# A change to a kernel

A Trainium2 kernel in Tile. Each change is traced through the code before it is run; then its result is given, and at the end why.

## The inputs

From the reference program:

~~~python
D_MODEL = 1024
BATCH = 1
SEQ = 2048
DEPTH = 1
ATTN_HEADS = 4
ATTN_HEAD_DIM = 64
ATTN_V_DIM = 2 * ATTN_HEAD_DIM
ATTN_WIDTH = ATTN_HEADS * ATTN_V_DIM
QK_COLS = ATTN_HEADS * 2 * ATTN_HEAD_DIM
Q_BLOCK = 128
CONV_CHANNELS = D_MODEL // 2
CONV_WIDTH = 31
N_BRANCHES = 2
IN_COLS = 2 * QK_COLS + ATTN_WIDTH + 2 * CONV_CHANNELS + N_BRANCHES * D_MODEL
N_GROUPS = 4
EXPERTS_PER_GROUP = 8
N_EXPERTS = N_GROUPS * EXPERTS_PER_GROUP
EXPERT_FF = D_MODEL // 2
TOP_K = 2
MOE_BLOCK = 128
PLE_DIM = 256
EPS = 1e-6
kernel_name = "hybrid_diffattn_conformer_hmoe_block"
~~~

The reference program's inputs, by name, type and shape:

~~~text
x: float32 [1, 2048, 1024]
p: float32 [1, 1, 2048, 256]
norm_mix: float32 [1, 1024]
w_in: float32 [1, 1024, 4608]
b_conv_in: float32 [1, 1024]
b_gate: float32 [1, 2048]
q_norm: float32 [1, 2, 64]
k_norm: float32 [1, 2, 64]
lambda_q1: float32 [1, 64]
lambda_k1: float32 [1, 64]
lambda_q2: float32 [1, 64]
lambda_k2: float32 [1, 64]
subln: float32 [1, 128]
w_attn_out: float32 [1, 512, 1024]
conv_w: float32 [1, 31, 512]
conv_b: float32 [1, 512]
conv_ln_g: float32 [1, 512]
conv_ln_b: float32 [1, 512]
w_conv_out: float32 [1, 512, 1024]
b_conv_out: float32 [1, 1024]
w_o: float32 [1, 1024, 1024]
norm_ffn: float32 [1, 1024]
w_router_group: float32 [1, 1024, 4]
b_router_group: float32 [1, 4]
w_router_expert: float32 [1, 1024, 32]
b_router_expert: float32 [1, 32]
w1: float32 [1, 32, 1024, 512]
w3: float32 [1, 32, 1024, 512]
w2: float32 [1, 32, 512, 1024]
norm_ple: float32 [1, 1024]
w_ple_gate: float32 [1, 1024, 1024]
b_ple_gate: float32 [1, 1024]
w_ple_proj: float32 [1, 256, 1024]
~~~

## The kernel

This version passes the check below. Parts that the changes do not touch are left out, as marked.

~~~python
import math
from contextlib import ExitStack
import numpy as np
import concourse.bass as bass
import concourse.tile as tile
from concourse import mybir
F32 = mybir.dt.float32
F32R = mybir.dt.float32r
BF16 = mybir.dt.bfloat16
I32 = mybir.dt.int32
AF = mybir.ActivationFunctionType
ALU = mybir.AluOpType
AX = mybir.AxisListType
PSUM = bass.MemoryType.PSUM
DRAM = bass.MemoryType.DRAM
P = 128
S = 2048
D = 1024
NT = S // P
NK = D // P
H = 4
HD = 64
C = 512
CW = 31
EPS = 1e-6
LAM_INIT = 0.8 - 0.6 * math.exp(0.0)
NE = 32
NG = 4
EPG = 8
FF = 512
HALF = 1024
HT = HALF // P
NSTAT = 2 * NE
NBLK = NSTAT + 48
PADS = 64
PV = {}
# ... lines 37 to 43 left out
NPV = _o
def f32(ap):
    return ap.bitcast(F32)
class K:
    def __init__(self, tc, A, out, stop=None):
        self.tc, self.nc, self.A, self.out = tc, tc.nc, A, out
        self.stop = stop
    def split(self, hi, lo, x, lo_eng=None):
        nc = self.nc
        nc.scalar.activation(hi, x, AF.Copy)
        (lo_eng or nc.vector).tensor_tensor(lo, x, f32(hi), ALU.subtract)
    def mm3(self, ps, lh, ll, rh, rl, start, stop):
        nc = self.nc
        nc.tensor.matmul(ps, lh, rh, start=start, stop=False)
        nc.tensor.matmul(ps, lh, rl, start=False, stop=False)
        nc.tensor.matmul(ps, ll, rh, start=False, stop=stop)
    def pv(self, name, j=0, n=1):
        a = PV[name][0] + j
        return self.pvt[:, a : a + n]
    def build(self):
        tc, nc = self.tc, self.nc
        with ExitStack() as ctx:
            cp = ctx.enter_context(tc.tile_pool(name="const", bufs=1))
            self.dr = ctx.enter_context(tc.tile_pool(name="scratch", bufs=1, space=DRAM))
            self.consts(cp)
            dr = self.dr
            self.QH = dr.tile([H, P, S], F32R, name="QH")
            self.QL = dr.tile([H, P, S], F32R, name="QL")
            self.KH = dr.tile([H, P, S], F32R, name="KH")
            self.KL = dr.tile([H, P, S], F32R, name="KL")
            self.V = dr.tile([H, P, NT, 2, P], F32R, name="V")
            self.G = dr.tile([16, P, S], F32, name="G")
            self.AT = dr.tile([4, P, S], F32, name="AT")
            self.HD = dr.tile([S, D], F32, name="HD")
            self.T = dr.tile([S + PADS, D], F32, name="T")
            self.Y = dr.tile([2 * (S + PADS), D], F32, name="Y")
            self.ctx = ctx
            self.CT = dr.tile([4, P, S], F32, name="CT")
# ... lines 82 to 85 left out
    def keep(self):
        cp = self.ctx.enter_context(self.tc.tile_pool(name="keep", bufs=1))
        self.L = cp.tile([P, NT, NG + NE], F32, name="L")
        self.wt = cp.tile([P, NT, 2], F32, name="wt")
        self.dst = cp.tile([P, NBLK], I32, name="dst")
        self.idx = cp.tile([P, NBLK], I32, name="idx")
        self.cnt = cp.tile([1, NE], I32, name="cnt")
        self.nov = cp.tile([1, NE], I32, name="nov")
        self.ovb = cp.tile([1, NE], I32, name="ovb")
    def consts(self, cp):
        nc, A = self.nc, self.A
        self.pvt = cp.tile([P, NPV], F32, name="pvt")
        nc.sync.dma_start(self.pvt, A["pv"])
        self.bc = cp.tile([P, 36 + 4 * HD], F32, name="bc")
        nc.sync.dma_start(self.bc, A["bc"])
        self.tokm = cp.tile([P, 2 * NT + 1], F32, name="tokm")
        nc.sync.dma_start(self.tokm, A["tokm"])
        cst = cp.tile([P, 4, P], F32, name="cst")
        nc.sync.dma_start(cst, A["cst"])
        self.ident = cst[:, 0, :]
        self.maskb = cp.tile([P, P], BF16, name="maskb")
        nc.vector.tensor_copy(self.maskb, cst[:, 1, :])
        self.identb = cp.tile([P, P], BF16, name="identb")
        nc.vector.tensor_copy(self.identb, cst[:, 0, :])
        self.trib = cp.tile([P, P], BF16, name="trib")
        nc.vector.tensor_copy(self.trib, cst[:, 2, :])
        self.iota = cst[:, 3, :]
        self.onesb = cp.tile([P, P], BF16, name="onesb")
        nc.vector.memset(self.onesb, 1.0)
        self.ones1 = cp.tile([P, 1], F32, name="ones1")
        nc.vector.memset(self.ones1, 1.0)
        self.eps = cp.tile([P, 1], F32, name="eps")
        nc.vector.memset(self.eps, EPS)
        self.qg8 = cp.tile([P, 1], F32, name="qg8")
        nc.vector.tensor_scalar_mul(self.qg8, self.pv("qg"), 1.0 / math.sqrt(HD))
        self.zero = cp.tile([P, P], F32, name="zero")
        nc.vector.memset(self.zero, 0.0)
    def rstd(self, pool, ss, shape, n, tag, bufs=None):
        nc = self.nc
        std = pool.tile(shape, F32, name=tag + "_std", tag=tag + "_std", bufs=bufs)
        nc.scalar.activation(std, ss, AF.Sqrt, bias=self.eps, scale=1.0 / n)
        nc.vector.reciprocal(std, std)
        return std
    def mix(self):
        tc, nc, A = self.tc, self.nc, self.A
        with ExitStack() as ctx:
            up = ctx.enter_context(tc.tile_pool(name="u", bufs=1))
            wp = ctx.enter_context(tc.tile_pool(name="w", bufs=4))
            sp = ctx.enter_context(tc.tile_pool(name="sp", bufs=2))
            cvp = ctx.enter_context(tc.tile_pool(name="cv", bufs=1))
            pp = ctx.enter_context(tc.tile_pool(name="pp", bufs=4, space=PSUM))
            px = ctx.enter_context(tc.tile_pool(name="px", bufs=4, space=PSUM))
            self.up, self.sp, self.pp, self.px, self.cvp = up, sp, pp, px, cvp
            self.avg512 = cvp.tile([P, P], F32, name="avg512")
            nc.vector.memset(self.avg512, 1.0 / C)
            self.halo = cvp.tile([P, 4, CW - 1], F32, name="halo")
            def weights(src, cols):
                hs, ls = [], []
                for q in range(2):
                    raw = wp.tile([P, 4, 384], F32, name="wraw", tag="wraw", bufs=2)[:, :, :cols]
                    nc.sync.dma_start(raw, src[q])
                    wh = wp.tile([P, 4, 384], F32R, name="wh", tag="wh")[:, :, :cols]
                    wl = wp.tile([P, 4, 384], F32R, name="wl", tag="wl")[:, :, :cols]
                    self.split(wh, wl, raw)
                    hs += [wh[:, i, :] for i in range(4)]
                    ls += [wl[:, i, :] for i in range(4)]
                return hs, ls
# ... lines 153 to 156 left out
            def fetch(st):
                kind, _, j = st
                if kind == "head":
                    return weights(A["wqkv"][j], 384)
                return weights(A["wcg"][j + (4 if kind == "gate" else 0)], 256)
            u, stats, w, self.taps = None, None, None, []
            for i, st in enumerate(steps):
                kind, hf, j = st
                t0 = hf * HALF
                if kind == "conv" and j == 0:
                    u = self.mix_u(t0)
                    co = cvp.tile([P, 4, HALF], F32, name="co", tag="co")
# ... lines 169 to 176 left out
    def pump(self, n):
        for f in self.taps[:n]:
            f()
        self.taps = self.taps[n:]
    def mix_u(self, t0):
        nc, A, sp, px = self.nc, self.A, self.sp, self.px
        uh = [self.up.tile([P, HALF], F32R, name=f"uh{k}", tag=f"uh{k}") for k in range(NK)]
        ul = [self.up.tile([P, HALF], F32R, name=f"ul{k}", tag=f"ul{k}") for k in range(NK)]
        for n in range(2):
            ss = sp.tile([P, 4], F32, name="ss", tag="ss")
            a = t0 + n * 512
            for t in range(4):
                xt = sp.tile([P, D], F32, name="xt", tag="xt")
# ... lines 190 to 192 left out
            R = px.tile([P, 512], F32, name="R", tag="px")
# ... lines 194 to 198 left out
            for k in range(NK):
                xT = sp.tile([P, 512], F32, name="xT", tag="xT")
# ... lines 201 to 204 left out
    def channel_major(self, w, u, c, n):
        ps = self.pp.tile([P, 512], F32, name="ps", tag="ps")
        cs, ns = slice(c * P, (c + 1) * P), slice(n * 512, (n + 1) * 512)
        for k in range(NK):
            self.mm3(ps, w[0][k][:, cs], w[1][k][:, cs], u[0][k][:, ns], u[1][k][:, ns], k == 0, k == NK - 1)
        return ps
    def mix_conv(self, j, t0, w, u, co):
        nc, sp = self.nc, self.sp
        cb = sp.tile([P, CW - 1 + HALF], F32, name="cb", tag="cb", bufs=3)
# ... lines 214 to 217 left out
        for n in range(2):
            pg = self.channel_major(w, u, 1, n)
            pa = self.channel_major(w, u, 0, n)
            sg = sp.tile([P, 512], F32, name="sg", tag="sg", bufs=3)
# ... lines 222 to 228 left out
        def tap(i):
            wi = self.pvt[:, cw + i : cw + i + 1]
            if i == 0:
                nc.vector.tensor_scalar(acc, cb[:, 0:HALF], wi, self.pv("conv_b", j), ALU.mult, ALU.add)
            else:
                nc.vector.scalar_tensor_tensor(acc, cb[:, i : i + HALF], wi, acc, ALU.mult, ALU.add)
        self.taps += [lambda i=i: tap(i) for i in range(CW)]
        self.pump(8)
    def mix_gate(self, j, t0, w, u):
        nc, sp = self.nc, self.sp
        for c in range(2):
            for n in range(2):
                ps = self.channel_major(w, u, c, n)
                sg = sp.tile([P, 512], F32, name="sg", tag="sg", bufs=3)
                nc.scalar.activation(sg, ps, AF.Sigmoid, bias=self.pv("b_gate", 2 * j + c))
                nc.scalar.dma_start(self.G[2 * j + c, :, t0 + n * 512 : t0 + (n + 1) * 512], sg)
                self.pump(2)
    def mix_head(self, h, t0, w, u):
        nc, sp, px = self.nc, self.sp, self.px
        (wh, wl), (uh, ul) = w, u
        for g in range(2):
            qk = sp.tile([P, 4, 256], F32, name="qk", tag="qk")
            ss = sp.tile([P, 4, 4], F32, name="qkss", tag="qkss")
            vt = sp.tile([P, 4, 2, P], F32R, name="vt", tag="vt")
            for i in range(4):
                ps = self.pp.tile([P, 512], F32, name="ps", tag="ps")[:, :384]
                ts = slice((g * 4 + i) * P, (g * 4 + i + 1) * P)
                for k in range(NK):
                    self.mm3(ps, uh[k][:, ts], ul[k][:, ts], wh[k], wl[k], k == 0, k == NK - 1)
                nc.scalar.copy(qk[:, i, :], ps[:, :256])
                sq = sp.tile([P, 256], F32, name="sq", tag="sq")
                nc.scalar.activation(sq, ps[:, :256], AF.Square)
# ... lines 261 to 263 left out
                self.pump(2)
            i0 = t0 // P + g * 4
            nc.scalar.dma_start(f32(self.V[h, :, i0 : i0 + 4]), f32(vt))
            r = self.rstd(sp, ss, [P, 4, 4], HD, "qk")
            tq = px.tile([P, 512], F32, name="tq", tag="px")
            tk = px.tile([P, 512], F32, name="tk", tag="px")
            for i in range(4):
                qn = sp.tile([P, 256], F32, name="qn", tag="qn")
# ... lines 272 to 276 left out
                )
                nc.tensor.transpose(tq[:, i * P : (i + 1) * P], qn[:, :P], self.ident)
                nc.tensor.transpose(tk[:, i * P : (i + 1) * P], qn[:, P:], self.ident)
            cs = slice(t0 + g * 512, t0 + (g + 1) * 512)
            for ps, gain, DH, DL in ((tq, self.qg8, self.QH, self.QL), (tk, self.pv("kg"), self.KH, self.KL)):
                hi = sp.tile([P, 512], F32R, name="qhi", tag="qhi")
                lo = sp.tile([P, 512], F32R, name="qlo", tag="qlo")
# ... lines 284 to 287 left out
    def mix_ln(self, co, t0):
        nc, sp, px = self.nc, self.sp, self.px
        for n in range(2):
            s = slice(n * 512, (n + 1) * 512)
            pm = px.tile([P, 512], F32, name="pm", tag="px")
            for j in range(4):
                nc.tensor.matmul(pm, self.avg512, co[:, j, s], start=j == 0, stop=j == 3)
            pvar = px.tile([P, 512], F32, name="pvar", tag="px")
            for j in range(4):
                nc.vector.tensor_tensor(co[:, j, s], co[:, j, s], pm, ALU.subtract)
                sq = sp.tile([P, 512], F32, name="lnsq", tag="sg", bufs=3)
                nc.scalar.activation(sq, co[:, j, s], AF.Square)
                nc.tensor.matmul(pvar, self.avg512, sq, start=j == 0, stop=j == 3)
            r = self.rstd(sp, pvar, [P, 512], 1.0, "ln", 1)
            for j in range(4):
                y = sp.tile([P, 512], F32, name="lny", tag="sg", bufs=3)
                nc.vector.tensor_tensor(y, co[:, j, s], r, ALU.mult)
                nc.scalar.activation(y, y, AF.Silu, bias=self.pv("ln_b", j), scale=self.pv("ln_g", j))
                nc.scalar.dma_start(self.CT[j, :, t0 + n * 512 : t0 + (n + 1) * 512], y)
    def attn(self):
        tc, nc = self.tc, self.nc
        with ExitStack() as ctx:
            kp = ctx.enter_context(tc.tile_pool(name="kv", bufs=2))
            ap = ctx.enter_context(tc.tile_pool(name="ap", bufs=4))
            sp = ctx.enter_context(tc.tile_pool(name="asp", bufs=2))
            pS = ctx.enter_context(tc.tile_pool(name="pS", bufs=2, space=PSUM))
            pT = ctx.enter_context(tc.tile_pool(name="pT", bufs=2, space=PSUM))
            pO = ctx.enter_context(tc.tile_pool(name="pO", bufs=1, space=PSUM))
            self.ap_, self.asp, self.pS, self.pT, self.pO = ap, sp, pS, pT, pO
            neglam = sp.tile([P, 1], F32, name="neglam", bufs=1)
            pr = sp.tile([P, 2, HD], F32, name="lampr", bufs=1)
            lam2 = sp.tile([P, 2], F32, name="lam2", bufs=1)
# ... lines 320 to 326 left out
            sub8 = sp.tile([P, 1], F32, name="sub8", bufs=1)
            nc.vector.tensor_scalar_mul(sub8, self.pv("subln"), 1.0 - LAM_INIT)
            todo = None
            for h in range(H):
                Kt = kp.tile([P, 2, S], F32R, name="Kt", tag="K")
                Vt = kp.tile([P, NT, 2, P], F32R, name="Vt", tag="V")
                for m in range(2):
                    ms = slice(m * HD, (m + 1) * HD)
                    nc.sync.dma_start(f32(Kt[:HD, m, :]), f32(self.KH[h, ms, :]))
                    nc.sync.dma_start(f32(Kt[HD:, m, :]), f32(self.KL[h, ms, :]))
                nc.sync.dma_start(f32(Vt), f32(self.V[h]))
                O = sp.tile([P, S], F32, name="O", tag="O")
                pst = pO.tile([P, NT], F32, name="pst", tag="st")
                for hf in range(2):
                    Qt = kp.tile([P, 4, HALF], F32R, name="Qt", tag="Q")
# ... lines 342 to 346 left out
                    for g in range(4):
                        probs = self.attn_probs(hf * 4 + g, g * 256, Qt, Kt)
                        if todo:
                            todo()
                        todo = lambda h=h, g=hf * 4 + g, probs=probs, Vt=Vt, O=O, pst=pst: (
                            self.attn_out(g, probs, Vt, O, pst), g == 7 and self.attn_norm(h, O, pst, sub8))
            todo()
    def attn_norm(self, h, O, pst, sub8):
        nc = self.nc
        r = self.rstd(self.asp, pst, [P, NT], P, "sub")
        for g in range(4):
            R = self.pT.tile([P, 512], F32, name="aR", tag="tp")
            for i in range(4):
                t = g * 4 + i
                nc.tensor.matmul(
                    R[:, i * P : (i + 1) * P], r[:, t : t + 1].to_broadcast([P, P]), self.ident, start=i == 0, stop=i == 3
                )
            o = O[:, g * 512 : (g + 1) * 512]
            nc.vector.scalar_tensor_tensor(o, o, sub8, R, ALU.mult, ALU.mult)
        nc.scalar.dma_start(self.AT[h], O)
    def attn_probs(self, g, q0, Qt, Kt):
        nc, sp = self.nc, self.asp
        nch = (2 * g + 4) // 4
        nm = sp.tile([P, 2, 2, 4], F32, name="nm", tag="nm")
        sums = sp.tile([P, 2, 2, 4], F32, name="sums", tag="sums")
        ps_ = []
        for qi in range(2):
            i = 2 * g + qi
            pr = self.ap_.tile([P, 2, S], F32, name="pr", tag="pr")
            ps_.append(pr)
            for c in range(nch):
                w = min(4, i + 1 - 4 * c) * P
                n = max(w, 256)
                sc = self.pS.tile([P, 2, 512], F32, name="sc", tag="sc")
                qs = slice(q0 + qi * P, q0 + (qi + 1) * P)
                for m in range(2):
                    ks = Kt[:, m, c * 512 : c * 512 + n]
                    last = c == nch - 1
                    nc.tensor.matmul(sc[:, m, :n], Qt[:, 2 * m, qs], ks, start=True, stop=False)
                    nc.tensor.matmul(sc[:, m, :n], Qt[:, 2 * m + 1, qs], ks, start=False, stop=not last)
                    if last:
                        nc.tensor.matmul(sc[:, m, w - P : w], self.identb, self.maskb, start=False, stop=True)
                nc.vector.tensor_reduce(nm[:, qi, :, c], sc[:, :, :w], AX.X, ALU.max, negate=True)
                for m in range(2):
# ... lines 391 to 394 left out
        s = sp.tile([P, 2, 2, 4], F32, name="s", tag="s")
        tot = sp.tile([P, 2, 2], F32, name="tot", tag="tot")
        if nch > 1:
            f = sp.tile([P, 2, 2, 4], F32, name="f", tag="f")
# ... lines 399 to 410 left out
        for qi in range(2):
            i = 2 * g + qi
            for c in range(nch):
                cs = slice(c * 512, c * 512 + min(4, i + 1 - 4 * c) * P)
                p0, p1 = ps_[qi][:, 0, cs], ps_[qi][:, 1, cs]
                if c % 2:
# ... lines 417 to 419 left out
                nc.vector.scalar_tensor_tensor(p0, p0, s[:, qi, 0, c : c + 1], p1, ALU.mult, ALU.add)
        return ps_
    def attn_out(self, g, ps_, Vt, O, pst):
        nc, sp = self.nc, self.asp
        po = self.pO.tile([P, 256], F32, name="po", tag="po")
        for b in range(g + 1):
            tp = self.pT.tile([P, 2, 256], F32, name="tp", tag="tp")
            for j in range(2):
                for qi in range(2):
                    kt = 2 * b + j
                    src = ps_[qi][:, 0, kt * P : (kt + 1) * P] if kt <= 2 * g + qi else self.zero
                    nc.tensor.transpose(tp[:, j, qi * P : (qi + 1) * P], src, self.ident)
            ah = sp.tile([P, 2, 256], F32R, name="ah", tag="ah", bufs=3)
            al = sp.tile([P, 2, 256], F32R, name="al", tag="al", bufs=3)
            self.split(ah, al, tp)
            for j in range(2):
                kt = 2 * b + j
                self.mm3(po, Vt[:, kt, 0, :], Vt[:, kt, 1, :], ah[:, j, :], al[:, j, :], kt == 0, kt == 2 * g + 1)
        nc.scalar.copy(O[:, g * 256 : (g + 1) * 256], po)
        sq = sp.tile([P, 256], F32, name="asq", tag="asq")
        nc.scalar.activation(sq, po, AF.Square)
        for qi in range(2):
            nc.tensor.matmul(pst[:, 2 * g + qi : 2 * g + qi + 1], sq[:, qi * P : (qi + 1) * P], self.ones1, start=True, stop=True)
    def merge(self):
        tc, nc, A = self.tc, self.nc, self.A
        with ExitStack() as ctx:
            wp = ctx.enter_context(tc.tile_pool(name="mw", bufs=3))
            mp = ctx.enter_context(tc.tile_pool(name="mm", bufs=1))
            sp = ctx.enter_context(tc.tile_pool(name="msp", bufs=2))
            pp = ctx.enter_context(tc.tile_pool(name="mpp", bufs=4, space=PSUM))
            px = ctx.enter_context(tc.tile_pool(name="mpx", bufs=2, space=PSUM))
            pr = ctx.enter_context(tc.tile_pool(name="mpr", bufs=1, space=PSUM))
            gffn = mp.tile([P, D], F32, name="gffn")
            nc.sync.dma_start(gffn, A["g_ffn"])
            wr = mp.tile([P, NK, 36], F32, name="wr")
            nc.sync.dma_start(wr, A["wr"])
            for k in range(NK):
                nc.sync.dma_start(self.T[S:, k * P : (k + 1) * P], self.zero[:PADS, :])
            steps = [(q, s) for q in range(4) for s in range(8)]
            def fetch(i):
                q, s = steps[i]
                raw = wp.tile([P, 2048], F32, name="mraw", tag="mraw", bufs=2)
                nc.sync.dma_start(raw, A["wac"][s] if s < 4 else A["wo"][s - 4])
                wh = wp.tile([P, 2048], F32R, name="mwh", tag="mwh")
                wl = wp.tile([P, 2048], F32R, name="mwl", tag="mwl")
                self.split(wh, wl, raw)
                return wh, wl
            def branch(src, q, tag):
                hi = mp.tile([P, 4, 512], F32R, name=tag + "h", tag=tag + "h")
                lo = mp.tile([P, 4, 512], F32R, name=tag + "l", tag=tag + "l")
                for j in range(4):
                    raw = sp.tile([P, 512], F32, name="braw", tag="braw", bufs=3)
                    nc.sync.dma_start(raw, src[j, :, q * 512 : (q + 1) * 512])
                    self.split(hi[:, j, :], lo[:, j, :], raw)
                return hi, lo
            w = fetch(0)
            bq = [branch(self.AT, 0, "ba"), branch(self.CT, 0, "bc")]
            for i, (q, st) in enumerate(steps):
# ... lines 478 to 480 left out
                if st == 0:
                    br = bq
                    mh = mp.tile([P, NK, 512], F32R, name="mh", tag="mh")
                    ml = mp.tile([P, NK, 512], F32R, name="ml", tag="ml")
                    hq = mp.tile([P, 4, D], F32, name="hq", tag="hq", bufs=2)
# ... lines 486 to 488 left out
                if st < 4:
                    wh, wl = (x.rearrange("p (j m k c) -> p j m k c", j=2, m=2, k=4) for x in cur)
                    for jj in range(2):
                        j = st * 2 + jj
                        ga = sp.tile([P, 2, 512], F32, name="ga", tag="ga")
# ... lines 494 to 496 left out
                        for m in range(2):
                            ps = pp.tile([P, 512], F32, name="mps", tag="mps")
                            for k in range(4):
                                self.mm3(
                                    ps, wh[:, jj, m, k, :], wl[:, jj, m, k, :], br[m][0][:, k, :], br[m][1][:, k, :], k == 0, k == 3
                                )
                            y.append(ps)
                        nc.vector.tensor_tensor(ga[:, 0, :], y[0], ga[:, 0, :], ALU.mult)
                        nc.vector.scalar_tensor_tensor(ga[:, 1, :], y[1], self.pv("b_co", j), ga[:, 1, :], ALU.add, ALU.mult)
                        nc.gpsimd.tensor_tensor(ga[:, 0, :], ga[:, 0, :], ga[:, 1, :], ALU.add)
                        self.split(mh[:, j, :], ml[:, j, :], ga[:, 0, :])
                    if st == 3 and q < 3:
                        bq = [branch(self.AT, q + 1, "ba"), branch(self.CT, q + 1, "bc")]
                else:
                    cc = st - 4
                    wh, wl = (x.rearrange("p (k c) -> p k c", k=NK) for x in cur)
                    for t in range(4):
                        ps = pp.tile([P, 512], F32, name="mps", tag="mps")[:, :256]
                        ts = slice(t * P, (t + 1) * P)
                        for k in range(NK):
                            self.mm3(ps, mh[:, k, ts], ml[:, k, ts], wh[:, k, :], wl[:, k, :], k == 0, k == NK - 1)
                        hs = hq[:, t, cc * 256 : (cc + 1) * 256]
                        nc.vector.tensor_tensor(hs, ps, hs, ALU.add)
                if st == 7:
                    self.merge_tail(q, hq, gffn, wr, sp, px, pr)
    def merge_tail(self, q, hq, gffn, wr, sp, px, pr):
        nc = self.nc
        ss = sp.tile([P, 4], F32, name="hss", tag="hss")
        for t in range(4):
            a = q * 512 + t * P
            junk = sp.tile([P, D], F32, name="tt", tag="tt")
# ... lines 528 to 530 left out
        for t in range(4):
            a = q * 512 + t * P
            tt = sp.tile([P, D], F32, name="tt", tag="tt")
            nc.vector.scalar_tensor_tensor(tt, hq[:, t, :], r[:, t : t + 1], gffn, ALU.mult, ALU.mult)
            nc.scalar.dma_start(self.T[a : a + P, :], tt)
            tT = sp.tile([P, NK, P], F32, name="tT", tag="tT")
            for g in range(2):
                ps = px.tile([P, 512], F32, name="tps", tag="tps")
                for k in range(4):
                    nc.tensor.transpose(ps[:, k * P : (k + 1) * P], tt[:, (g * 4 + k) * P : (g * 4 + k + 1) * P], self.ident)
                nc.scalar.copy(tT[:, g * 4 : g * 4 + 4, :], ps.rearrange("p (k c) -> p k c", k=4))
            lp = pr.tile([P, 36], F32, name="lp", tag="lp")
            for k in range(NK):
                nc.tensor.matmul(lp, tT[:, k, :], wr[:, k, :], start=k == 0, stop=k == NK - 1)
            nc.vector.tensor_tensor(self.L[:, q * 4 + t, :], lp, self.bc[:, :36], ALU.add)
    def route(self):
        tc, nc = self.tc, self.nc
        V = nc.vector
        with ExitStack() as ctx:
            rp = ctx.enter_context(tc.tile_pool(name="rt", bufs=1))
            pp = ctx.enter_context(tc.tile_pool(name="rps", bufs=1, space=PSUM))
            n = 0
            def new(*shape, dt=F32):
                nonlocal n
                n += 1
                return rp.tile([P, *shape], dt, name=f"r{n}")
            def bc(ap, shape, axis):
                return ap.unsqueeze(axis).to_broadcast([P, *shape])
            def first(vals, top, k):
                eq, c, o = new(NT, k), new(NT, k), new(NT, k)
                V.tensor_tensor(eq, vals, bc(top, (NT, k), 2), ALU.is_equal)
                io = bc(self.iota[:, :k], (NT, k), 1)
                V.tensor_scalar(c, eq, -64.0, 64.0, ALU.mult, ALU.add)
                V.tensor_tensor(c, c, io, ALU.add)
                i = new(NT)
                V.tensor_reduce(i, c, AX.X, ALU.min)
                V.tensor_tensor(o, io, bc(i, (NT, k), 2), ALU.is_equal)
                return o
            L = self.L
            gl, el = L[:, :, :NG], L[:, :, NG:].rearrange("p t (g e) -> p t g e", g=NG)
# ... lines 571 to 606 left out
            E = []
            for o in (o1, o2):
                e = new(NT, NG, EPG)
                V.tensor_tensor(e, bc(og, (NT, NG, EPG), 3), bc(o, (NT, NG, EPG), 2), ALU.mult)
                E.append(e.rearrange("p t g e -> p t (g e)"))
            Sb = new(NT, NE, dt=BF16)
            V.tensor_tensor(Sb, E[0], E[1], ALU.add)
            pre = pp.tile([P, NT, NE], F32, name="pre")
            tot = pp.tile([P, NT, NE], F32, name="tot")
            nc.tensor.matmul(pre, self.trib, Sb, start=True, stop=True)
            nc.tensor.matmul(tot, self.onesb, Sb, start=True, stop=True)
            base = new(NT + 1, NE)
            V.memset(base[:, 0, :], 0.0)
            for t in range(NT):
                V.tensor_tensor(base[:, t + 1, :], base[:, t, :], tot[:, t, :], ALU.add)
            pos = new(NT, NE)
            V.tensor_tensor(pos, base[:, :NT, :], pre, ALU.add)
            cnt = base[:, NT, :]
            V.tensor_copy(self.cnt, cnt[:1, :])
            nbi, nb = new(NE, dt=I32), new(NE)
            V.tensor_scalar_add(nb, cnt, float(P - 1))
            V.tensor_copy(nbi, nb)
# ... lines 629 to 631 left out
            V.tensor_scalar(nb, nb, -2.0, 0.0, ALU.add, ALU.max)
            a, b = new(NE), new(NE)
            V.memset(a[:, :1], 0.0)
            V.tensor_copy(a[:, 1:], nb[:, : NE - 1])
            d = 1
            while d < NE:
                V.tensor_copy(b[:, :d], a[:, :d])
                V.tensor_tensor(b[:, d:], a[:, d:], a[:, : NE - d], ALU.add)
                a, b = b, a
                d *= 2
            V.tensor_copy(self.ovb, a[:1, :])
            pk, ek, ok = new(NT, 2), new(NT, 2), new(NT, 2)
            for k in range(2):
                for dst, src in ((pk, pos), (ek, bc(self.iota[:, :NE], (NT, NE), 1)), (ok, bc(a, (NT, NE), 1))):
                    tmp = new(NT, NE)
                    V.tensor_tensor(tmp, E[k], src, ALU.mult)
                    V.tensor_reduce(dst[:, :, k], tmp, AX.X, ALU.add)
            pi, bi, mi = new(NT, 2, dt=I32), new(NT, 2, dt=I32), new(NT, 2, dt=I32)
            V.tensor_copy(pi, pk)
# ... lines 651 to 661 left out
            pi_ = pp.tile([P, NBLK], F32, name="pidx")
            for t in range(NT):
                for k in range(2):
                    oh = rp.tile([P, P], F32, name="oh", tag="oh", bufs=4)
                    V.tensor_scalar(oh, self.iota, mf[:, t, k : k + 1], None, ALU.is_equal)
                    ob = rp.tile([P, NBLK], F32, name="ob", tag="ob", bufs=4)
                    V.tensor_scalar(ob, self.iota[:, :NBLK], blk[:, t, k : k + 1], self.tokm[:, 2 * t + k : 2 * t + k + 1], ALU.is_equal, ALU.mult)
                    i = 2 * t + k
                    nc.tensor.matmul(pi_, oh, ob, start=i == 0, stop=i == 2 * NT - 1)
            free = new(NBLK)
            V.tensor_scalar(free, pi_, 0.0, self.tokm[:, 2 * NT :], ALU.is_ge, ALU.mult)
            V.scalar_tensor_tensor(self.dst, pi_, 2.0 * S, free, ALU.add, ALU.add)
            V.tensor_single_scalar(self.idx, self.dst, 1, ALU.arith_shift_right)
    def moe(self):
        tc, nc, A = self.tc, self.nc, self.A
        ET = mybir.EngineType
        ctx = self.ctx
        self.wp = ctx.enter_context(tc.tile_pool(name="ew", bufs=8))
        self.ep = ctx.enter_context(tc.tile_pool(name="ep", bufs=2))
        self.eu = ctx.enter_context(tc.tile_pool(name="eu", bufs=4, space=PSUM))
        self.et = ctx.enter_context(tc.tile_pool(name="et", bufs=2, space=PSUM))
        self.ed = ctx.enter_context(tc.tile_pool(name="ed", bufs=2, space=PSUM))
        engines = [ET.PE, ET.Activation, ET.DVE, ET.Pool, ET.SP]
        w = [self.chunk(A["w13"][0, c]) for c in range(4)] + [self.chunk(A["w2"][0, c]) for c in range(2)]
        xs = self.gather(self.idx[:, 0:1])
        for e in range(NE):
            xs1 = self.gather(self.idx[:, 2 * e + 1 : 2 * e + 2])
            self.block(w, xs, self.dst[:, 2 * e : 2 * e + 1])
            nw = []
            if e + 1 < NE:
                xs = self.gather(self.idx[:, 2 * e + 2 : 2 * e + 3])
                nw = [self.chunk(A["w13"][e + 1, c]) for c in range(2)]
            n = nc.values_load(self.cnt[0:1, e : e + 1], engines=engines, min_val=0, max_val=S)
            with tc.If(n > P):
                self.block(w, xs1, self.dst[:, 2 * e + 1 : 2 * e + 2])
                with tc.If(n > 2 * P):
                    nb = nc.values_load(self.nov[0:1, e : e + 1], engines=engines, min_val=0, max_val=NT)
                    ob = nc.values_load(self.ovb[0:1, e : e + 1], engines=engines, min_val=0, max_val=32)
                    with tc.For_i(2, nb, 1) as i:
                        b = ob + i + (NSTAT - 2)
                        ix = self.ep.tile([P, 1], I32, name="ix", tag="ix")
                        nc.gpsimd.tensor_copy(ix, self.idx[:, bass.ds(b, 1)])
                        dx = self.ep.tile([P, 1], I32, name="dx", tag="dx")
                        nc.gpsimd.tensor_copy(dx, self.dst[:, bass.ds(b, 1)])
                        self.block(w, self.gather(ix), dx)
            if e + 1 < NE:
                nw += [self.chunk(A["w13"][e + 1, c]) for c in range(2, 4)] + [self.chunk(A["w2"][e + 1, c]) for c in range(2)]
            w = nw
    def chunk(self, src, lo_eng=None):
        nc = self.nc
        raw = self.wp.tile([P, 2048], F32, name="eraw", tag="eraw", bufs=2)
        nc.sync.dma_start(raw, src)
        wh = self.wp.tile([P, 2048], F32R, name="ewh", tag="ewh")
        wl = self.wp.tile([P, 2048], F32R, name="ewl", tag="ewl")
        self.split(wh, wl, raw, lo_eng)
        return wh, wl
    def gather(self, idx):
        xs = self.ep.tile([P, D], F32, name="xs", tag="xs", bufs=3)
        self.nc.gpsimd.indirect_dma_start(
            out=xs, out_offset=None, in_=self.T[:, :], in_offset=bass.IndirectOffsetOnAxis(ap=idx, axis=0)
        )
        return xs
    def turned(self, x):
        nc = self.nc
        xh = self.ep.tile([P, NK, P], F32R, name="xh", tag="xh")
        xl = self.ep.tile([P, NK, P], F32R, name="xl", tag="xl")
        for g in range(2):
            ps = self.et.tile([P, 512], F32, name="tps", tag="et")
            for k in range(4):
                c = g * 4 + k
                nc.tensor.transpose(ps[:, k * P : (k + 1) * P], x[:, c * P : (c + 1) * P], self.ident)
            s = slice(g * 4, g * 4 + 4)
            self.split(xh[:, s, :], xl[:, s, :], ps.rearrange("p (k c) -> p k c", k=4))
        return xh, xl
    def block(self, w, xs, dst):
        nc, ep = self.nc, self.ep
        xh, xl = self.turned(xs)
        hs = []
        for f in range(2):
            u = []
            for m in range(2):
                wh, wl = (x.rearrange("p (k c) -> p k c", k=NK) for x in w[2 * f + m])
                ps = self.eu.tile([P, 256], F32, name="ups", tag="eu")
                for k in range(NK):
                    self.mm3(ps, xh[:, k, :], xl[:, k, :], wh[:, k, :], wl[:, k, :], k == 0, k == NK - 1)
                u.append(ps)
            hd = ep.tile([P, 256], F32, name="hd", tag="hd")
            nc.scalar.activation(hd, u[0], AF.Silu)
            nc.vector.tensor_tensor(hd, hd, u[1], ALU.mult)
            hs.append(hd)
        yd = [self.ed.tile([P, 512], F32, name="yd", tag="ed") for _ in range(2)]
        for f in range(2):
            ps = self.et.tile([P, 512], F32, name="hps", tag="et")[:, :256]
            for k in range(2):
                nc.tensor.transpose(ps[:, k * P : (k + 1) * P], hs[f][:, k * P : (k + 1) * P], self.ident)
            hh = ep.tile([P, 256], F32R, name="hh", tag="hh")
            hl = ep.tile([P, 256], F32R, name="hl", tag="hl")
            self.split(hh, hl, ps)
            wh, wl = (x.rearrange("p (k c) -> p k c", k=2) for x in w[4 + f])
            for n in range(2):
                for k in range(2):
                    ks, ns = slice(k * P, (k + 1) * P), slice(n * 512, (n + 1) * 512)
                    self.mm3(yd[n], hh[:, ks], hl[:, ks], wh[:, k, ns], wl[:, k, ns], f == 0 and k == 0, f == 1 and k == 1)
        y = ep.tile([P, D], F32, name="y", tag="y", bufs=3)
        nc.vector.tensor_copy(y[:, :512], yd[0])
        nc.scalar.copy(y[:, 512:], yd[1])
        nc.gpsimd.indirect_dma_start(
            out=self.Y[:, :], out_offset=bass.IndirectOffsetOnAxis(ap=dst, axis=0), in_=y, in_offset=None
        )
    def ple(self):
        nc, A, ep = self.nc, self.A, self.ep
        wg = [self.chunk(A["wpg"][c]) for c in range(4)]
        wq, wql = (x.rearrange("p (k c) -> p k c", k=2) for x in self.chunk(A["wpp"]))
        gb = self.wp.tile([P, 2, D], F32, name="gb", tag="eraw", bufs=2)
        nc.sync.dma_start(gb, A["gbple"])
        for t in range(NT):
            a = t * P
            h2 = ep.tile([P, D], F32, name="h2", tag="h2")
            nc.sync.dma_start(h2, self.HD[a : a + P, :])
            for k in range(2):
                ys = ep.tile([P, D], F32, name="ys", tag="xs", bufs=3)
                nc.sync.dma_start(ys, self.Y[:, :].rearrange("(s k) d -> s k d", k=2)[a : a + P, k, :])
                nc.vector.scalar_tensor_tensor(h2, ys, self.wt[:, t, k : k + 1], h2, ALU.mult, ALU.add)
            hn = ep.tile([P, D], F32, name="hn", tag="y", bufs=3)
            ss = ep.tile([P, 1], F32, name="pss", tag="pss")
            nc.scalar.activation(hn, h2, AF.Square, accum_out=ss)
            r = self.rstd(ep, ss, [P, 1], D, "p")
            nc.vector.scalar_tensor_tensor(hn, h2, r, gb[:, 0, :], ALU.mult, ALU.mult)
            xh, xl = self.turned(hn)
            pt = ep.tile([P, 2, P], F32, name="pt", tag="hd")
            nc.sync.dma_start(pt, A["pT"][t])
            ph = ep.tile([P, 2, P], F32R, name="ph", tag="hh")
            pl = ep.tile([P, 2, P], F32R, name="pl", tag="hl")
            self.split(ph, pl, pt)
            pd = []
            for n in range(2):
                ps = self.ed.tile([P, 512], F32, name="pd", tag="ed")
                for k in range(2):
                    ns = slice(n * 512, (n + 1) * 512)
                    self.mm3(ps, ph[:, k, :], pl[:, k, :], wq[:, k, ns], wql[:, k, ns], k == 0, k == 1)
                pd.append(ps)
            sg = ep.tile([P, D], F32, name="psg", tag="y", bufs=3)
            for c in range(4):
                wh, wl = (x.rearrange("p (k c) -> p k c", k=NK) for x in wg[c])
                ps = self.eu.tile([P, 256], F32, name="gps", tag="eu")
                for k in range(NK):
                    self.mm3(ps, xh[:, k, :], xl[:, k, :], wh[:, k, :], wl[:, k, :], k == 0, k == NK - 1)
                cs = slice(c * 256, (c + 1) * 256)
                nc.vector.tensor_tensor(sg[:, cs], ps, gb[:, 1, cs], ALU.add)
                nc.scalar.activation(sg[:, cs], sg[:, cs], AF.Sigmoid)
            for n in range(2):
                ns = slice(n * 512, (n + 1) * 512)
                nc.vector.tensor_tensor(sg[:, ns], sg[:, ns], pd[n], ALU.mult)
            nc.gpsimd.tensor_tensor(sg, sg, h2, ALU.add)
            nc.scalar.dma_start(self.out[a : a + P, :], sg)
def layout(inputs):
# ... lines 818 to 821 left out
    def cols(*parts):
        return np.concatenate([w[..., i : i + n] for i, n in parts], -1).transpose(0, 2, 1, 3)
    def pc(v):
        return v.reshape(-1, P).T
    pv = np.concatenate([
        pc(a["norm_mix"]), pc(a["b_conv_in"]), pc(a["b_gate"]), pc(a["q_norm"].reshape(-1)), pc(a["k_norm"].reshape(-1)),
# ... lines 828 to 831 left out
    cst = np.stack([
        np.eye(P), np.where(i[None, :] <= i[:, None], 0.0, -1e30), i[:, None] < i[None, :], np.broadcast_to(i, (P, P)),
    ], 1).astype(np.float32)
    def bcast(*vs):
        v = np.concatenate(vs)
        return np.broadcast_to(v, (P, v.size))
    we, wc = a["w_attn_out"].reshape(4, P, 4, 2, P), a["w_conv_out"].reshape(4, P, 4, 2, P)
    w13 = np.stack([a["w1"], a["w3"]], 1).reshape(NE, 2, NK, P, 2, 256)
    out = {
        "tokm": np.concatenate([
            (np.arange(2 * S, dtype=np.float32) - 2 * S).reshape(NT, P, 2).transpose(1, 0, 2).reshape(P, -1), i[:, None],
        ], 1),
        "wac": np.stack([we, wc]).transpose(3, 2, 4, 0, 1, 5).reshape(4, P, 2048),
        "wo": a["w_o"].reshape(NK, P, 4, 256).transpose(2, 1, 0, 3).reshape(4, P, 2048),
        "g_ffn": bcast(a["norm_ffn"]),
        "wr": np.concatenate([a["w_router_group"], a["w_router_expert"]], 1).reshape(NK, P, 36).transpose(1, 0, 2),
        "w13": w13.transpose(0, 4, 1, 3, 2, 5).reshape(NE, 4, P, 2048),
        "w2": a["w2"].reshape(NE, 2, 2, P, D).transpose(0, 1, 3, 2, 4).reshape(NE, 2, P, 2048),
        "wpg": a["w_ple_gate"].reshape(NK, P, 4, 256).transpose(2, 1, 0, 3).reshape(4, P, 2048),
        "wpp": a["w_ple_proj"].reshape(2, P, D).transpose(1, 0, 2).reshape(P, 2048),
        "gbple": np.stack([bcast(a["norm_ple"]), bcast(a["b_ple_gate"])], 1),
# ... lines 853 to 858 left out
    }
    return {k: f(v) for k, v in out.items()}
def body(tc, A, out, stop=None):
    k = K(tc, A, out, stop)
    k.build()
    return k
def kernel(**inputs):
    import concourse.bacc as bacc
    from concourse.bass_utils import run_bass_kernel_spmd
    nc = bacc.Bacc("TRN2", target_bir_lowering=False, num_devices=1)
    arrays = {f"in_{k}": v for k, v in layout(inputs).items()}
    A = {k[3:]: nc.dram_tensor(k, v.shape, mybir.dt.from_np(v.dtype), kind="ExternalInput").ap() for k, v in arrays.items()}
    out = nc.dram_tensor("out", (S, D), F32, kind="ExternalOutput").ap()
    with tile.TileContext(nc) as tc:
        body(tc, A, out)
    r = run_bass_kernel_spmd(nc, [arrays], core_ids=[0])
    return r.results[0]["out"].reshape(1, S, D)
~~~

## The check

Each version is built for the chip and then run in the instruction-level simulator with its race detector on. The run must end, and the outputs must be finite and agree with the reference within bounds. A version can fail by a data race, a semaphore race, a deadlock, NaN or inf, wrong values, a read of memory that it has not written, or a refusal by the build. The simulator fills memory that was never written with NaN and refuses most reads of bytes that still belong to an earlier tile. Tile gives a tile its slot at its first write; tiles of one tag take their slots in the order in which the code first writes them, while other ready work may be reordered; a deadlock over slots is found when the kernel is built.

## Change 1, to the kernel above

~~~diff
--- before.py
+++ after.py
@@ -682,18 +682,31 @@
         self.et = ctx.enter_context(tc.tile_pool(name="et", bufs=2, space=PSUM))
         self.ed = ctx.enter_context(tc.tile_pool(name="ed", bufs=2, space=PSUM))
         engines = [ET.PE, ET.Activation, ET.DVE, ET.Pool, ET.SP]
+        col = lambda t, b: t[:, b : b + 1]
         w = [self.chunk(A["w13"][0, c]) for c in range(4)] + [self.chunk(A["w2"][0, c]) for c in range(2)]
-        xs = self.gather(self.idx[:, 0:1])
+        xs0, xs1 = self.gather(col(self.idx, 0)), self.gather(col(self.idx, 1))
+        xt = self.turned(xs0)
+        xs0 = self.gather(col(self.idx, 2))
         for e in range(NE):
-            xs1 = self.gather(self.idx[:, 2 * e + 1 : 2 * e + 2])
-            self.block(w, xs, self.dst[:, 2 * e : 2 * e + 1])
             nw = []
             if e + 1 < NE:
-                xs = self.gather(self.idx[:, 2 * e + 2 : 2 * e + 3])
                 nw = [self.chunk(A["w13"][e + 1, c]) for c in range(2)]
+            def early():
+                nonlocal xs1, xt1
+                xt1 = self.turned(xs1)
+                if e + 1 < NE:
+                    xs1 = self.gather(col(self.idx, 2 * e + 3))
+            def late():
+                nonlocal xs0, xt
+                if e + 1 < NE:
+                    xt = self.turned(xs0)
+                if e + 2 < NE:
+                    xs0 = self.gather(col(self.idx, 2 * e + 4))
+            xt1 = None
+            self.block(w, xt, col(self.dst, 2 * e), early, late)
             n = nc.values_load(self.cnt[0:1, e : e + 1], engines=engines, min_val=0, max_val=S)
             with tc.If(n > P):
-                self.block(w, xs1, self.dst[:, 2 * e + 1 : 2 * e + 2])
+                self.block(w, xt1, col(self.dst, 2 * e + 1))
                 with tc.If(n > 2 * P):
                     nb = nc.values_load(self.nov[0:1, e : e + 1], engines=engines, min_val=0, max_val=NT)
                     ob = nc.values_load(self.ovb[0:1, e : e + 1], engines=engines, min_val=0, max_val=32)
@@ -703,7 +716,7 @@
                         nc.gpsimd.tensor_copy(ix, self.idx[:, bass.ds(b, 1)])
                         dx = self.ep.tile([P, 1], I32, name="dx", tag="dx")
                         nc.gpsimd.tensor_copy(dx, self.dst[:, bass.ds(b, 1)])
-                        self.block(w, self.gather(ix), dx)
+                        self.block(w, self.turned(self.gather(ix, "y"), "s"), dx)
             if e + 1 < NE:
                 nw += [self.chunk(A["w13"][e + 1, c]) for c in range(2, 4)] + [self.chunk(A["w2"][e + 1, c]) for c in range(2)]
             w = nw
@@ -713,15 +726,17 @@
         nc.sync.dma_start(raw, src)
         wh = self.wp.tile([P, 2048], F32R, name="ewh", tag="ewh")
         wl = self.wp.tile([P, 2048], F32R, name="ewl", tag="ewl")
-        self.split(wh, wl, raw, lo_eng)
+        for i in range(2):
+            c = slice(i * 1024, (i + 1) * 1024)
+            self.split(wh[:, c], wl[:, c], raw[:, c], lo_eng)
         return wh, wl
-    def gather(self, idx):
-        xs = self.ep.tile([P, D], F32, name="xs", tag="xs", bufs=3)
+    def gather(self, idx, tag="xs"):
+        xs = self.ep.tile([P, D], F32, name="xs", tag=tag, bufs=3)
         self.nc.gpsimd.indirect_dma_start(
             out=xs, out_offset=None, in_=self.T[:, :], in_offset=bass.IndirectOffsetOnAxis(ap=idx, axis=0)
         )
         return xs
-    def turned(self, x):
+    def turned(self, x, sfx=""):
         nc = self.nc
         xh = self.ep.tile([P, NK, P], F32R, name="xh", tag="xh")
         xl = self.ep.tile([P, NK, P], F32R, name="xl", tag="xl")
@@ -733,37 +748,47 @@
             s = slice(g * 4, g * 4 + 4)
             self.split(xh[:, s, :], xl[:, s, :], ps.rearrange("p (k c) -> p k c", k=4))
         return xh, xl
-    def block(self, w, xs, dst):
+    def block(self, w, xt, dst, early=lambda: None, late=lambda: None):
         nc, ep = self.nc, self.ep
-        xh, xl = self.turned(xs)
-        hs = []
-        for f in range(2):
-            u = []
-            for m in range(2):
-                wh, wl = (x.rearrange("p (k c) -> p k c", k=NK) for x in w[2 * f + m])
-                ps = self.eu.tile([P, 256], F32, name="ups", tag="eu")
-                for k in range(NK):
-                    self.mm3(ps, xh[:, k, :], xl[:, k, :], wh[:, k, :], wl[:, k, :], k == 0, k == NK - 1)
-                u.append(ps)
+        xh, xl = xt
+        def up(f, m):
+            wh, wl = (x.rearrange("p (k c) -> p k c", k=NK) for x in w[2 * f + m])
+            ps = self.eu.tile([P, 256], F32, name="ups", tag="eu")
+            for k in range(NK):
+                self.mm3(ps, xh[:, k, :], xl[:, k, :], wh[:, k, :], wl[:, k, :], k == 0, k == NK - 1)
+            return ps
+        def gated(u, v):
             hd = ep.tile([P, 256], F32, name="hd", tag="hd")
-            nc.scalar.activation(hd, u[0], AF.Silu)
-            nc.vector.tensor_tensor(hd, hd, u[1], ALU.mult)
-            hs.append(hd)
-        yd = [self.ed.tile([P, 512], F32, name="yd", tag="ed") for _ in range(2)]
-        for f in range(2):
+            nc.scalar.activation(hd, u, AF.Silu)
+            nc.vector.tensor_tensor(hd, hd, v, ALU.mult)
+            return hd
+        def turn(hd):
             ps = self.et.tile([P, 512], F32, name="hps", tag="et")[:, :256]
             for k in range(2):
-                nc.tensor.transpose(ps[:, k * P : (k + 1) * P], hs[f][:, k * P : (k + 1) * P], self.ident)
+                nc.tensor.transpose(ps[:, k * P : (k + 1) * P], hd[:, k * P : (k + 1) * P], self.ident)
             hh = ep.tile([P, 256], F32R, name="hh", tag="hh")
             hl = ep.tile([P, 256], F32R, name="hl", tag="hl")
             self.split(hh, hl, ps)
+            return hh, hl
+        def down(f, n, ht):
             wh, wl = (x.rearrange("p (k c) -> p k c", k=2) for x in w[4 + f])
-            for n in range(2):
-                for k in range(2):
-                    ks, ns = slice(k * P, (k + 1) * P), slice(n * 512, (n + 1) * 512)
-                    self.mm3(yd[n], hh[:, ks], hl[:, ks], wh[:, k, ns], wl[:, k, ns], f == 0 and k == 0, f == 1 and k == 1)
+            for k in range(2):
+                ks, ns = slice(k * P, (k + 1) * P), slice(n * 512, (n + 1) * 512)
+                self.mm3(yd[n], ht[0][:, ks], ht[1][:, ks], wh[:, k, ns], wl[:, k, ns], f == 0 and k == 0, f == 1 and k == 1)
+        h0 = gated(up(0, 0), up(0, 1))
+        early()
+        u = up(1, 0)
+        t0 = turn(h0)
+        h1 = gated(u, up(1, 1))
+        yd = [self.ed.tile([P, 512], F32, name="yd", tag="ed") for _ in range(2)]
+        down(0, 0, t0)
+        t1 = turn(h1)
+        down(0, 1, t0)
+        late()
+        down(1, 0, t1)
+        down(1, 1, t1)
         y = ep.tile([P, D], F32, name="y", tag="y", bufs=3)
-        nc.vector.tensor_copy(y[:, :512], yd[0])
+        nc.scalar.copy(y[:, :512], yd[0])
         nc.scalar.copy(y[:, 512:], yd[1])
         nc.gpsimd.indirect_dma_start(
             out=self.Y[:, :], out_offset=bass.IndirectOffsetOnAxis(ap=dst, axis=0), in_=y, in_offset=None
~~~

### Trace

1. The diff, in order.
   - `moe` prologue: two gathers (columns 0 and 1 of `self.idx`), `xt = self.turned(xs0)`, and a third gather (column 2). Tags xs, xh, xl, et.
   - `moe` loop: the closures `early` and `late` turn and gather ahead; both the plain block and the `If` block receive turned tiles.
   - Dynamic loop: `self.turned(self.gather(ix, "y"), "s")`. Tags y, xh, xl, et.
   - `chunk`: the split is done in two halves of 1024 columns.
   - `gather`: the tag becomes a parameter. `turned`: a parameter `sfx` is added.
   - `block`: reordered into `up`, `gated`, `turn`, `down`; `yd[0]` is copied out by `nc.scalar.copy` rather than VectorE.

2. Names and scopes. `early` and `late` declare `nonlocal xs1, xt1` and `nonlocal xs0, xt`. All four are bound in `moe`, with `xt1 = None` before the call. Both closures run inside the same trip's `self.block(...)`, so `e` has the intended value. `down` reads `yd`, which is assigned before `down(0, 0, t0)`. In the `If`, `xt1` is already set, because `early()` runs unconditionally in the first block. No unbound name remains.

3. Indices. Before trip 0, xs0 = column 0 is turned, xs1 = column 1 and the new xs0 = column 2. Trip 0: `early` turns column 1 and gathers 3; `late` turns column 2 and gathers 4. Trip 15: the block uses column 30, `early` turns 31 and gathers 33, `late` turns 32 and gathers 34. Trip 30: `early` turns 61 and gathers 63; `late` turns 62, and `e + 2 < NE` fails, so it gathers nothing. Trip 31: `early` turns 63 only; `late` does nothing. The `dst` columns 2e and 2e+1 match those rows. Values and bounds agree.

4. Tag xs has 3 slots. After the prologue columns 1 and 2 are live, and column 0 ends with its transposes. In `early` the gather of column 2e+3, written after the turn of 2e+1, takes a free slot; in `late` that of 2e+4, written after the turn of 2e+2, takes another. At most three are held and two stay live across the `If`. Nothing here waits on a later read.

5. PSUM. `eu` has 4 slots and a block makes four `up` tiles: `h0` releases two, `h1` the others. `et` has 2: the four transposing groups (early's two, `t0`, `t1`, late's two) are each emptied by a split written directly after. Could a split wait on something behind it? Each split needs only its transposes and an SBUF slot, so `et` drains. `ed` has 2; the `yd` tiles end at the two scalar copies.

6. Accumulation. `yd[0]` takes `down(0,0)` with start at f == 0 and k == 0, and ends in `down(1,0)`; `yd[1]` takes `down(0,1)` and `down(1,1)`. `late()` places transposes between them, but in `et` banks. The Trainium skill on PSUM says that a first_mm matmul clears the bits of its own 2 KiB bank, so separate tiles, each padded to a bank, do not disturb the two open groups. Each f contributes its own `ht` and `w[4 + f]`. The sums are those of the old order.

7. `hd`, `hh`, `hl` have 2 slots each. h0 and h1, t0 and t1 fit; t0 is read last by `down(0, 1, t0)`, t1 by `down(1, 1, t1)`. `nc.scalar.copy(y[:, :512], yd[0])` reads PSUM and writes fp32 SBUF, which ScalarE may do.

8. `chunk`: halves 0:1024 and 1024:2048 cover all 2048 columns of `wh` and `wl`; both are written before any matmul. Weight slots: 6 held by `w` plus 2 by `nw` equals 8 before the `If`, and the remaining 4 pairs of chunks are traced after it, as before.

9. Tags xh and xl, in `ep` with `bufs=2`. Which tiles are live?
   Prologue: xt(0) takes slot 0.
   Trip 0 `early`: xt1(0) takes slot 1.
   Trip 0 `late`: xt(1) needs a slot. xt(0) is read last by `up(1, 1)`, traced before `late()`, so xt(1) takes slot 0.
   At the `If`: slot 0 holds xt(1), read by the plain block of trip 1, after the `If`; slot 1 holds xt1(0), read inside the `If` by `self.block(w, xt1, col(self.dst, 1))`.

10. The dynamic loop inside the inner `If` then calls `turned(..., "s")`. Does "s" give separate slots? The signature is `def turned(self, x, sfx=""):`, but the body remains `xh = self.ep.tile([P, NK, P], F32R, name="xh", tag="xh")` and the same for xl. `sfx` is used nowhere. So the loop's tile is a third xh against two slots.

11. Can slot 0 be given up? No: xt(1) has been written, and its readers are the next trip's `up` matmuls, behind the whole `If`. An `If` is scheduled as a discrete unit, so those matmuls cannot be moved inside or ahead of the loop.

12. Can slot 1? xt1(0) was allocated and written outside the `If`. A release depends on all accessors of its tile, and the last of those are in the conditional body. If the release belongs to the outer level where the tile was made, it follows the end of the `If`, while the loop inside the `If` needs it. The loop's first xh write waits for the end of the unit containing it, which is a cycle. Had the release been allowed inside the outer branch, after the second block, slot 1 might serve the loop. The printed code does not show this directly.

13. Does the old code settle it? There, `block` made its xh within the same `If` or loop body, so no xh crossed the boundary. xs1 did cross, but xs had a third slot free for the loop's gather. The weights also crossed, and new chunks followed the `If`. So no old tile had to give its slot up inside a conditional to something allocated there. The change is the first to demand it.

14. A conditional release is also awkward on the not-taken path: with n <= 128 the branch body does not run, yet slot 1 must be free for xt1(1) in trip 1. A release after the `If` covers both paths. That favours the cycle of step 12. It is present for trips 0 to 30, independent of the routing counts, since slots are resolved while the kernel is built; in trip 31 no next xt is made and slot 0 is free.

15. The y tag for the loop's gather: 3 slots, the gathered tile ends with its transposes, and the block's own y takes another. No trouble there. The SBUF total gains no new tag or size, so space does not grow.

16. Weighing. Values, indices, accumulation flags and operand legality close in steps 3 to 8. The one serious place is `tag="xh"` with `bufs=2`: the next expert's xt and this expert's xt1 fill both slots across the `If`, and the loop within wants a third because `sfx` is ignored. The forecast is a slot deadlock found at build; the remaining doubt is whether xt1's slot can be released inside the branch.

Verdict before the run: it deadlocks (chance of passing: 33 in 100).

### Result

The version deadlocked.

~~~text
DeadlockException: Deadlock detected!
Tile h2_35515 (needed by I-35516, InstDMACopy from kernel.py::805) is waiting for a slot of tag 'h2' (without tag= or offset=, a tile's tag is its name) of pool 'ep' (bufs=2); all of that tag's slots are held by h2_35187, h2_35351.
Tile xs_16063 (needed by I-16066, InstDMACopy from kernel.py::735) is waiting for a slot of tag 'xs' (without tag= or offset=, a tile's tag is its name) of pool 'ep' (bufs=3); all of that tag's slots are held by xs_15338, xs_15439, xs_15962.
Tile xh_15677 (needed by I-15475, BassTileConditionalBlock from kernel.py::708) is waiting for a slot of tag 'xh' (without tag= or offset=, a tile's tag is its name) of pool 'ep' (bufs=2); all of that tag's slots are held by xh_15322, xh_15423.
Tile ewh_15847 (needed by I-15849, InstActivation from kernel.py::53) is waiting for a slot of tag 'ewh' (without tag= or offset=, a tile's tag is its name) of pool 'ew' (bufs=8); all of that tag's slots are held by ewh_15179, ewh_15187, ewh_15195, ewh_15203, ewh_15211, ewh_15219, ewh_15255, ewh_15263.
Tile eraw_15861 (needed by I-15862, InstDMACopy from kernel.py::726) is waiting for a slot of tag 'eraw' (without tag= or offset=, a tile's tag is its name) of pool 'ew' (bufs=2); all of that tag's slots are held by eraw_15845, eraw_15853.
If the tiles on a line above must be live at the same time, raise bufs= for their tag or give some of them another tag.
  line 897, in kernel: with tile.TileContext(nc) as tc:
~~~

## Trying a fix

Steps 9 to 12 found it: xh_15677 is the dynamic loop's tile, needed by conditional block I-15475; xh_15322 is `xt1`, xh_15423 the next `xt`. The xs, ewh, eraw and h2 lines follow. The unused `sfx` needs real storage; tag "y" offers three slots, for xl too.

~~~diff
--- before.py
+++ after.py
@@ -717,5 +717,5 @@
                         dx = self.ep.tile([P, 1], I32, name="dx", tag="dx")
                         nc.gpsimd.tensor_copy(dx, self.dst[:, bass.ds(b, 1)])
-                        self.block(w, self.turned(self.gather(ix, "y"), "s"), dx)
+                        self.block(w, self.turned(self.gather(ix, "y"), ("y", "y"), 3), dx)
             if e + 1 < NE:
                 nw += [self.chunk(A["w13"][e + 1, c]) for c in range(2, 4)] + [self.chunk(A["w2"][e + 1, c]) for c in range(2)]
@@ -737,8 +737,8 @@
         )
         return xs
-    def turned(self, x, sfx=""):
+    def turned(self, x, tags=("xh", "xl"), bufs=2):
         nc = self.nc
-        xh = self.ep.tile([P, NK, P], F32R, name="xh", tag="xh")
-        xl = self.ep.tile([P, NK, P], F32R, name="xl", tag="xl")
+        xh = self.ep.tile([P, NK, P], F32R, name="xh", tag=tags[0], bufs=bufs)
+        xl = self.ep.tile([P, NK, P], F32R, name="xl", tag=tags[1], bufs=bufs)
         for g in range(2):
             ps = self.et.tile([P, 512], F32, name="tps", tag="et")
~~~

The loop no longer asks for xh or xl slots. Its gathered rows, xh and xl fill the three y slots; the rows end with their transposes, so the block's output y takes that slot. Earlier y tiles end with their scatters, ahead of the loop. Each tile is 4 KiB per partition, so SBUF does not grow. The risk is the exact count of three, with no slot spare, and F32R tiles sharing a tag with F32 ones. Chance of passing: 84 in 100.

The patched version passed the check.

The pass confirms that the loop's xh and xl fit in tag y and that the build finds no other deadlock; nothing was run on a chip. The patch cures the fault for the check and keeps the turning ahead. It gives up the spare y slots: the loop's tiles wait for earlier y scatters, and its output waits for the gathered rows' transposes.

## Why change 1 failed

The message shows it: the conditional block waits while both slots of tag xh, of which its body needs another for the loop's tile, are held, one by the next `xt` and one by `xt1`, even though `self.block(w, xt1, ...)`, the last reader of `xt1`, precedes the loop. Before the change each block turned its own rows, so every xh and xl was made and released in the unit that read it.

On a chip. The build stops while the instructions are being ordered, so no program exists and nothing reaches a chip.

The trace in hindsight. The forecast was right, by the true cause. Steps 9 and 10 decided it: two slots filled across the `If`, and `sfx` unused. The result does not by itself settle the doubt left open in step 12, whether `xt1`'s slot can be released inside the branch: the conditional block itself waits while both xh slots are held. Steps 12 and 14 rested on a guess about releases, which the message does not contradict, and the patched version, whose loop asks for no xh or xl slot, passes.

One sentence of step 13 is false as worded: "no old tile had to give its slot up inside a conditional to something allocated there". In the old kernel the second block, inside the conditional, already made four tiles of tag `et` (two in `turned`, two `hps`) over two slots, so the earlier ones gave theirs up there. What is true is that no tile made before the `If` had to give its slot up inside it, and that no xh tile made before the `If` was still to be read in or after it.

Step 5 miscounts: its list, two in `early`, `t0`, `t1` and two in `late`, makes six transposing groups, not four; its conclusion about `et` is not affected.

Step 11 gives too wide a reason. A discrete unit keeps outside work from going inside the `If`, not from going ahead of it: `eraw_15845` and `eraw_15853`, made by chunks traced after the `If`, already hold slots in the message. What keeps the next trip's last `up` matmuls back is that they need weights from those chunks, and `ewh_15847` waits for slots that include those of `w`, which the `If` still reads.

To carry over. When a change moves a tile's production ahead of a conditional block, count the slots of its tag held by tiles made before that block and still to be read in or after it, and see that enough slots, at least one, are left over for the tiles of that tag that the block's body makes; check too that a new suffix argument really reaches `tag=`.
